# A change to a kernel

A Trainium2 kernel in raw Bass. Each change is traced through the code before it is run; then its result is given, and at the end why.

## The inputs

From the reference program:

~~~python
D_MODEL = 1024
BATCH = 1
SEQ = 256
DEPTH = 2
PLE_DIM = 256
N_EVEN = (DEPTH + 1) // 2
N_ODD = DEPTH // 2
DA_HEADS = 4
DA_HEAD_DIM = 64
DA_V_DIM = 2 * DA_HEAD_DIM
DA_QK_WIDTH = DA_HEADS * 2 * DA_HEAD_DIM
DA_WIDTH = DA_HEADS * DA_V_DIM
HG_HEADS = 4
HG_KDIM = 128
HG_VDIM = 128
HG_KWIDTH = HG_HEADS * HG_KDIM
HG_WIDTH = HG_HEADS * HG_VDIM
HG_CHUNK = 64
DL_HEADS = 16
DL_HEAD_DIM = D_MODEL // DL_HEADS
DL_PAIRS = ((128, 1), (512, 4), (2048, 16))
FFN_DIM = 4 * D_MODEL
ROPE_THETA = 500000.0
ROT_DIM = 64 // 4
ALPHA = (2 * DEPTH) ** 0.25
BETA = (8 * DEPTH) ** -0.25
LN_EPS = 1e-5
Q_BLOCK = 128
GRID_W = 64
CTX_LEN = 256
HEAD_DIM = 64
GLA_HEADS = 4
NA_HEADS = 6
SWA_HEADS = 6
SWA_KV_HEADS = 2
GLA_W = GLA_HEADS * HEAD_DIM
NA_W = NA_HEADS * HEAD_DIM
SWA_W = SWA_HEADS * HEAD_DIM
SWA_KV_W = SWA_KV_HEADS * HEAD_DIM
MIX_WIDTH = GLA_W + NA_W + SWA_W
GLA_RANK = 16
GLA_TAU = 16.0
GLA_CHUNK = 64
NA_KH = 8
NA_KW = 16
NA_QW = 16
NA_CB = NA_KW + NA_QW
def setup_inputs(seed=0):
    out = dict(first_inputs(seed))
    for name, value in second_inputs(seed + 1).items():
        if name != "x":
            out[name + "_2"] = value
    return out
def setup_inputs(seed=0):
    import zlib
    import numpy as np
    out = dict(_drawn_inputs(seed))
    spreads = {}
    factors = {'da_lambda': 8.0,
     'da_subln_g': 8.0,
     'hg_lb_logits': 8.0,
     'hg_norm_g': 8.0,
     'ple_norm_g': 4.135,
     'norm_mix_2': 4.272,
     'norm_ffn_2': 3.006,
     'gla_wa2_f_2': 2.898,
     'gla_norm_2': 8.0,
     'na_rpb_2': 8.0,
     'swa_sink_2': 8.0}
    for name, (base, spread) in spreads.items():
        noise = np.random.default_rng([zlib.crc32(name.encode()), seed]).standard_normal(out[name].shape)
        drawn = base * np.exp(spread * noise) if base else spread * noise
        out[name] = jnp.asarray(drawn.astype(out[name].dtype))
    for name, factor in factors.items():
        out[name] = (out[name] * factor).astype(out[name].dtype)
    return out
~~~

## The kernel

This version passes the check below. Parts that the changes do not touch are left out, as marked.

~~~python
import math
from contextlib import ExitStack
import numpy as np
import concourse.bass as bass
from concourse import mybir
from concourse.alu_op_type import AluOpType as ALU
F32 = mybir.dt.float32
F32R = mybir.dt.float32r
U32 = mybir.dt.uint32
ACT = mybir.ActivationFunctionType
AX = mybir.AxisListType
P = 128
D = 1024
DC = D // P
SEQ = 256
CTX = 256
T2 = CTX + SEQ
NQ = SEQ // P
# ... lines 19 to 21 left out
DFF = 2816
# ... lines 23 to 85 left out
TB = 8
RING, SPLIT = 5, 3
RING_SIDE, SPLIT_SIDE = 2, 2
RING_MOD = 8
MAIN_TILES, MOD_TILES = 410, 96
FFN_PART = 16
DFF_PARTS = [range(0, 8), range(8, 16), range(16, 22)]
# ... lines 93 to 99 stand in the diff
SECOND_CONSTS = ["cos2", "sin2", "rot2", "window", "near"]
LNEXP, EXPTANH = "natural_log_exp_and_others", "exp_and_others"
TABLES = {"exp": (LNEXP, EXPTANH), "ln": (LNEXP,), "tanh": (EXPTANH,), "silu": ("silu_and_others",),
          "sigmoid": ("sigmoid_and_others",)}
BIGNUM = 3.0e38
# ... lines 105 to 110 left out
class Lane:
    def __init__(self, k, eng, lag):
        self.k, self.eng, self.lag = k, eng, lag
        self.clock, self.known, self.parts, self.last = 0.0, {}, [], None
        self.rows_cols = P, P
    def wait_ge(self, signal, mark):
        assert mark.of is signal
        if self.known.get(signal, 0) < mark.n:
            self.eng.wait_ge(signal.sem, mark.n)
            self.known[signal] = mark.n
    def wait_for(self, mark):
        self.wait_ge(mark.of, mark)
    def tick(self, signal, us, *names, by=1, later=0.0):
        self.clock += us
        signal.n += by
        self.last = Mark(signal, signal.n, self.clock + self.lag + later)
        for name in names:
            assert name not in self.k.marks, name
            self.k.marks[name] = self.last
        return signal.sem, by
# ... lines 131 to 136 left out
class Slots:
    def __init__(self, k, ids, state=None, later=(), once=None):
        self.k, self.first, self.later, self.once = k, list(ids), list(later), once
        self.state = {} if state is None else state
    def take(self, lane, name):
        marks = self.k.marks
        def order(i):
            after, turn = self.state.get(i, (None, 0))
            return -1.0 if after is None else marks[after].time if after in marks else math.inf, turn
        while True:
            more = self.once is None or self.once in marks
            ids = self.first + self.later if more else self.first
            at = min(ids, key=order)
            after, _ = self.state.get(at, (None, 0))
            if after is None or after in marks:
                break
            yield [self.state[i][0] for i in ids] + ([] if more else [self.once])
        self.state[at] = name, 1 + max((t for _, t in self.state.values()), default=0)
        if after is not None:
            lane.wait_for((yield after))
        return at
# ... lines 158 to 195 left out
def A_us(n):
    return 0.2 + n / 1200.0
def V_us(n):
    return 0.15 + n / 960.0
def G_us(n):
    return 0.3 + n / 230.0
class Program:
    def __init__(self, nc, ctx, io):
        self.nc, self.io, self.ctx = nc, io, ctx
        self.T, self.A, self.V = Lane(self, nc.tensor, 0.25), Lane(self, nc.scalar, 0.2), Lane(self, nc.vector, 0.12)
        self.G, self.D = Lane(self, nc.gpsimd, 0.2), Lane(self, nc.sync, 0.0)
        self.lanes = [self.T, self.A, self.V, self.G, self.D]
        self.marks, self.bank_of, self.tmp_of, self.sq_of, self.made_in = {}, {}, {}, {}, {}
        self.counter = signal = lambda name: Signal(ctx.enter_context(nc.semaphore(name)))
        self.s_products = signal("products_done")
# ... lines 211 to 215 left out
        self.s_copied, self.s_exps, self.s_squares = signal("products_copied"), signal("exps_done"), signal("squares_done")
        self.s_rstd, self.s_xh, self.s_act = signal("rstd_done"), signal("x_high_done"), signal("scalar_steps")
        self.s_act_bg = signal("scalar_steps_bg")
        self.s_x_done, self.s_xl, self.s_vec = signal("x_done"), signal("x_low_done"), signal("vector_steps")
# ... lines 220 to 229 left out
        self.side = Stream(self, "side", RING_SIDE, SPLIT_SIDE, second_tiles("c", 0) + second_tiles("c", 1))
# ... lines 231 to 245 left out
        self.side.low, self.side.high = (own("low_side", RING_SIDE, TB * P, dt=F32R),
                                         own("high_side", SPLIT_SIDE, TB * P, dt=F32R))
# ... lines 248 to 291 left out
                    self.hidden["ffn", layer] = [sb(s, f"hidden_{n}{layer}", FFN_PART, SEQ, dt=F32R)
                                                 for n in ("high", "low")]
# ... lines 294 to 303 left out
        self.mix = {}
        with ExitStack() as two:
            self.c |= {n: sb(two, "c_" + n, CONST[n].shape[1]) for n in SECOND_CONSTS}
            with ExitStack() as s:
                for layer in range(DEPTH):
                    with ExitStack() as s:
# ... lines 310 to 315 left out
                        with ExitStack() as t:
                            b = lambda n, *shape: sb(t, f"x_{n}{layer}", *shape)
                            m |= late if layer else dict(T=halves(b("scores", 2, 1024)), PT=halves(b("turned", 2, 1024)),
                                                         NB=b("nb", 2, 1024))
# ... lines 320 to 328 left out
            for layer in range(DEPTH):
                m = self.mix["c", layer] = {}
                self.keys_and_values(m, lambda n, *shape: sb(two, f"c_{n}{layer}", *shape))
                m |= dict(end=sb(two, f"c_gla_end{layer}", 4, P))
                if layer == 0:
# ... lines 334 to 341 left out
                                      PT=halves(b("turned", 2, 512)))
                    with ExitStack() as s:
                        self.hidden["c", layer] = [sb(s, f"c_hidden_{n}{layer}", DFF_PART, SEQ, dt=F32R)
                                                   for n in ("high", "low")]
                else:
                    self.recurrence(m, 1, c.small, lambda n, *shape: sb(two, f"c_gla_{n}{layer}", *shape), False)
# ... lines 348 to 354 stand in the diff
    def keys_and_values(self, m, b):
        m |= dict(nk=b("nk", 3, SEQ), sk=b("sk", 1, SEQ), SW=b("swapped", SEQ), V=b("v", 2, 512))
    def recurrence(self, m, n_sets, small, b, outputs=True):
        m |= dict(gk=b("gk", 2, SEQ), z=b("z", 1, SEQ), GV=b("gv", 2, 256), keT=b("keT", 2, P)[:], S=b("state", 3, P)[:])
        m["decay"] = [b(n, SEQ)[:, :] for n in ("log_decay", "sum", "sum_from_end")]
# ... lines 360 to 367 left out
    def tables(self, function):
        if self.loaded not in TABLES[function]:
            self.loaded = TABLES[function][0]
            self.nc.scalar.preload_act_table_set(self.loaded)
            self.A.spend(1.3)
    def add(self, lane, part, rank=0):
        lane.parts.append([part, None, rank])
# ... lines 375 to 404 left out
    for i, half in enumerate((slice(0, DC // 2), slice(DC // 2, DC))):
# ... lines 406 to 427 left out
def sync_tiles(k, st):
    nc, D_ = k.nc, k.D
    n = MAIN_TILES if st.plan is None else len(st.plan)
    if st is k.side:
        D_.wait_for((yield "mod used", MOD_TILES - 1))
# ... lines 433 to 449 left out
def scalar_high(k, st):
    nc, A = k.nc, k.A
    for j in range(MAIN_TILES if st.plan is None else len(st.plan)):
# ... lines 453 to 455 left out
        nc.scalar.copy(st.high[:, j % st.n_split, :], st.ring[:, j % st.n_ring, :]).then_inc(
            *A.tick(st.s_high, A_us(TB * P), (st.name, "high", j)))
def vector_low(k, st):
    nc, V = k.nc, k.V
# ... lines 460 to 473 left out
def products(k, w, names, outs, columns, ks, moving):
    nc, T, st = k.nc, k.T, w.stream
    for i, c in enumerate(ks):
        for key, out, (name, layer, col) in zip(names, outs, columns):
# ... lines 478 to 484 left out
            if c == ks[-1]:
                m.then_inc(*T.tick(k.s_products, 3 * pass_us(n), key, *used))
# ... lines 487 to 496 left out
def product(k, w, key, free, name, layer, col, ks, moving, slots=None, n=SEQ):
    yield from to_begin(k, w, moving(ks[0]))
    b = yield from (slots or w.gemm).take(k.T, free)
    k.bank_of[key] = b
    yield from products(k, w, [key], [k.bank[b][:, 0:n]], [(name, layer, col)], ks, moving)
def rows_product(k, w, keys, frees, name, layer, cols, stationary):
# ... lines 503 to 506 left out
        k.bank_of[key] = yield from w.gemm.take(T, free)
        banks.append(k.bank[k.bank_of[key]])
    for c in range(DC):
        wh, wl, used = yield from weights(k, st, [(name, layer, c, col) for col in cols])
        for i, bank in enumerate(banks):
# ... lines 512 to 517 left out
            if c == DC - 1:
                m.then_inc(*T.tick(k.s_products, 3 * pass_us(n), keys[i], *mine))
# ... lines 520 to 524 left out
def moving_x(k, w, name):
    def get(c):
        k.T.wait_ge(k.s_xl, (yield name(c)))
        return w.XH[:, c, :], w.XL[:, c, :]
    return get
def moving_early(k, tag):
    def get(c):
        k.T.wait_ge(k.s_xl, (yield tag, "early", c))
        return k.early_high[:, c, :], k.early_low[:, c, :]
    return get
def scalar_early(k, w, layer, tag, section, prod):
    nc, A = k.nc, k.A
# ... lines 537 to 539 left out
    for i in range(DC):
        A.wait_ge(k.s_x_done, (yield prod, "added", i))
        if i == 0:
            nc.scalar.copy(k.early_high[:, :, SEQ:EARLY_W], sh).then_inc(
                *A.tick(k.s_xh, 0.25, (tag, "early high", "shift")))
        nc.scalar.activation(k.early_high[:, i, 0:SEQ], w.X[:, i, :], ACT.Copy, scale=w.gs[:, i:i + 1]).then_inc(
            *A.tick(k.s_xh, A_us(SEQ), (tag, "early high", i)))
def vector_early(k, w, layer, tag, section):
    nc, V = k.nc, k.V
    sh = k.mod[:, layer, section:section + DC, w.at].unsqueeze(2).to_broadcast([P, DC, EARLY_W - SEQ])
    V.wait_ge(k.s_xh, (yield tag, "early high", "shift"))
    nc.vector.tensor_tensor(k.early_low[:, :, SEQ:EARLY_W], sh, k.early_high[:, :, SEQ:EARLY_W].bitcast(F32),
                            ALU.subtract).then_inc(*V.tick(k.s_xl, 0.2))
    for i in range(DC):
        V.wait_ge(k.s_xh, (yield tag, "early high", i))
        nc.vector.scalar_tensor_tensor(k.early_low[:, i, 0:SEQ], w.X[:, i, :], w.gs[:, i:i + 1],
                                       k.early_high[:, i, 0:SEQ].bitcast(F32), ALU.mult, ALU.subtract).then_inc(
            *V.tick(k.s_xl, V_us(SEQ), (tag, "early", i)))
def vector_early_copies(k, w, tag, norm, jobs):
    nc, V = k.nc, k.V
    for i, dst in jobs:
        V.wait_ge(k.s_rstd, (yield norm, "rstd"))
        V.wait_ge(k.s_products, (yield tag, "product", i))
# ... lines 563 to 570 stand in the diff
        k.T.wait_ge(k.s_xl, (yield name(c)))
        s = slice(i * P, (i + 1) * P)
        return w.XH[:, c, s], w.XL[:, c, s]
    return get
def x_high(k):
    nc, A, x = k.nc, k.A, k.px
    for i in range(DC):
        A.wait_ge(k.s_xload[i // 4], (yield "x loaded", i // 4))
        nc.scalar.copy(x.XH[:, i, :], x.X[:, i, :]).then_inc(*A.tick(k.s_xh, A_us(SEQ), ("xh", "start", i)))
def x_low(k):
    nc, V, x = k.nc, k.V, k.px
# ... lines 582 to 587 left out
    nc, V = k.nc, k.V
# ... lines 589 to 596 left out
def scalar_setup(k):
    nc, A = k.nc, k.A
# ... lines 599 to 602 left out
    nc.scalar.activation(k.cs[:, :, 0:2], cc.rearrange("p (c s) -> p c s", s=2), ACT.Silu).then_inc(
# ... lines 604 to 608 left out
    for layer in range(DEPTH):
# ... lines 610 to 642 left out
def scalar_modulations(k):
    nc, A = k.nc, k.A
    for layer in range(DEPTH):
        for i in range(MOD_PASSES):
# ... lines 647 to 649 left out
            nc.scalar.copy(k.rows[:, :], k.bank[k.bank_of["rows", layer, i]][:, 0:256]).then_inc(
                *A.tick(k.s_act_bg, A_us(256), ("row", layer, i)))
def vector_modulations(k):
    nc, V = k.nc, k.V
    for layer in range(DEPTH):
        for i in range(MOD_PASSES):
            V.wait_ge(k.s_mod_turned, (yield "mod turned", layer, i))
            bank = k.bank[k.bank_of["mod turned", layer, i]]
            for s in range(2):
                m = k.mod[:, layer, 8 * i:8 * i + 8, s].rearrange("p (j b) -> p j b", b=2)
                turned = bank[:, 0:256].rearrange("p (b j r) -> p j b r", b=2, r=32)[:, :, :, s]
                bias = k.col("b_mod", 48 * layer + 8 * i, 8).rearrange("p (j b) -> p j b", b=2)
                nc.vector.tensor_tensor(m, turned, bias, ALU.add).then_inc(
                    *V.tick(k.s_vec_bg, 0.25, *([("mod", layer, i)] if s else [])))
def rstd(k, mean, out, eps, read, key):
    nc, A = k.nc, k.A
# ... lines 666 to 668 left out
    nc.scalar.activation(out, mean, ACT.Ln, bias=k.c["cols"][:, eps:eps + 1]).then_inc(
        *A.tick(k.s_rstd, A_us(n), read))
    A.wait_ge(k.s_rstd, A.last)
    k.tables("exp")
    nc.scalar.activation(out, out, ACT.Exp, scale=-0.5).then_inc(*A.tick(k.s_rstd, A_us(n), key))
# ... lines 674 to 732 left out
def tensor_turns(k, w, tag, units, banks, Tt):
    nc, T = k.nc, k.T
    for i, u in enumerate(units):
        blocks = blocks_of(u, Tt[i % len(Tt)])
        for j in range(len(u["rows"])):
            T.wait_ge(k.s_scaled, (yield tag, "scaled", i, j))
# ... lines 739 to 751 left out
def tensor_values(k, w, tag, units, banks, PT):
    nc, T = k.nc, k.T
    for one in sets_of(units):
# ... lines 755 to 762 left out
        for kt in range(keys):
            for i in one:
                u, PTi = units[i], PT[i % len(PT)].rearrange("p (a q) -> p a q", q=SEQ)
                k.bank_of[tag, "out", i] = b
                if kt % 2 == 0:
                    T.wait_for((yield tag, "copied", i, kt // 2))
# ... lines 769 to 779 left out
    nc, V = k.nc, k.V
# ... lines 781 to 805 left out
def turned_copies(k, lane, signal, copy, us, tag, u, i, PT, on_scalar):
    for pair in pairs_of(u):
# ... lines 808 to 812 left out
        bank = k.bank[k.bank_of[tag, "turned", i, pair]]
        _, runs = turned_runs(u["blocks"], pair)
        for kt, q0, cols in runs:
            at = (kt % 2) * SEQ + q0
            last = [(tag, "copied", i, pair)] if kt == runs[-1][0] else []
            copy(PT[i % len(PT)][:, kt * SEQ + q0:kt * SEQ + q0 + cols], bank[:, at:at + cols]).then_inc(
                *lane.tick(signal, us(cols), *last))
def vector_normalise(k, w, tag, u, i, Tt):
    nc, V = k.nc, k.V
# ... lines 822 to 837 left out
    if u["diff"]:
        scaled = V.last
        nc.vector.tensor_scalar(rd[:, h:2 * h], rd[:, h:2 * h], k.neglam, None, ALU.mult).then_inc(*V.tick(k.s_vec, 0.15))
        V.wait_ge(k.s_vec, V.last)
        V.wait_ge(k.s_scaled, scaled)
# ... lines 843 to 848 left out
def scalar_attention(k, w, tag, units, Tt, PT):
    nc, A = k.nc, k.A
    n, lag = len(units), len(Tt) // 2
    for step in range(n + lag):
        if step < n:
# ... lines 854 to 863 left out
            if sink is not None:
                k.tables("exp")
                nc.scalar.activation(es[:, 0:j + 1], nm[:, 0:j + 1], ACT.Exp, bias=sink).then_inc(
# ... lines 867 to 869 left out
def scalar_store_high(k, tag, units, high, free):
    nc, A = k.nc, k.A
    for i, u in enumerate(units):
        if u["last"]:
# ... lines 874 to 876 left out
            nc.scalar.copy(high(u["to"]), k.bank[k.bank_of[tag, "out", i]][:, 0:SEQ]).then_inc(
                *A.tick(k.s_xh, A_us(SEQ), (tag, "stored high", i)))
def vector_store_low(k, tag, units, high, low, name):
    nc, V = k.nc, k.V
# ... lines 881 to 887 left out
def tensor_rope(k, w, tag, chunks, rot, source=None):
    nc, T = k.nc, k.T
    for i, dst in chunks:
        T.wait_ge(k.s_copied, (yield source or tag, "copied", i))
# ... lines 892 to 895 left out
        nc.tensor.matmul(k.bank[b][:, 0:SEQ], rot, dst, start=True, stop=True).then_inc(
            *T.tick(k.s_turns, T_us(SEQ, 4), (tag, "turn", i)))
        yield None
def vector_rope(k, w, tag, chunks, cos, sin):
    nc, V = k.nc, k.V
    for i, dst in chunks:
        V.wait_ge(k.s_turns, (yield tag, "turn", i))
        j = yield from w.tmp.take(V, (tag, "rope", i))
        tmp = w.TMP[:, j, :]
        nc.vector.tensor_tensor(tmp, k.bank[k.bank_of[tag, "turn", i]][:, 0:SEQ], sin, ALU.mult).then_inc(
            *V.tick(k.s_vec, V_us(SEQ), (tag, "sin", i)))
        nc.vector.tensor_tensor(dst, dst, cos, ALU.mult).then_inc(*V.tick(k.s_vec, V_us(SEQ)))
        V.wait_ge(k.s_vec, V.last)
        nc.vector.tensor_tensor(dst, dst, tmp, ALU.add).then_inc(*V.tick(k.s_vec, V_us(SEQ), (tag, "rope", i)))
        yield None
def scalar_copies(k, tag, jobs):
    nc, A = k.nc, k.A
    for i, dst, scale, func, after in jobs:
        for name in after:
            A.wait_for((yield name))
        A.wait_ge(k.s_products, (yield tag, "product", i))
        n = dst.shape[1]
        nc.scalar.activation(dst, k.bank[k.bank_of[tag, "product", i]][:, 0:n], func, scale=scale).then_inc(
            *A.tick(k.s_copied, A_us(n), (tag, "copied", i)))
def tensor_rms(k, w, tag, n_parts, n, stat):
    nc, T = k.nc, k.T
    yield tag, "square", n_parts - 1
    for i in range(n_parts):
# ... lines 924 to 927 left out
        nc.tensor.matmul(k.bank[b][:, 0:n], stat, w.SQ[:, k.sq_of[tag, i], 0:n], start=True, stop=True).then_inc(
            *T.tick(k.s_sums, T_us(n, 4), (tag, "sum", i)))
def scalar_rms(k, w, tag, parts, needs, eps, rs):
    nc, A = k.nc, k.A
# ... lines 932 to 942 left out
def vector_rms(k, tag, parts, g, gates, rs, factor=1.0):
    nc, V = k.nc, k.V
    for i, x in enumerate(parts):
        n = math.prod(x.shape[1:])
        V.wait_ge(k.s_rstd, (yield tag, "rstd", i))
# ... lines 948 to 950 left out
        if gates is not None:
            name, gate = gates[i]
            V.wait_ge(k.s_vec, V.last)
            V.wait_for((yield name))
            nc.vector.scalar_tensor_tensor(x, x, factor, gate, ALU.mult, ALU.mult).then_inc(
                *V.tick(k.s_vec, V_us(n), (tag, "normed", i)))
def scalar_mixed(k, tag, parts, high, free):
    nc, A = k.nc, k.A
    for i, x in enumerate(parts):
# ... lines 960 to 962 left out
        nc.scalar.copy(high[i], x).then_inc(*A.tick(k.s_xh, A_us(math.prod(x.shape[1:])), (tag, "high", i)))
def vector_mixed(k, tag, parts, high, low, names):
    nc, V = k.nc, k.V
# ... lines 966 to 969 left out
def vector_residual(k, w, tag, prod, alpha, before, summed):
    nc, V = k.nc, k.V
    rs = w.RS[:, 0, 0:SEQ]
    for i in range(DC):
        V.wait_ge(k.s_products, (yield prod, "product", i))
# ... lines 975 to 977 left out
        nc.vector.scalar_tensor_tensor(x, x, alpha, k.bank[k.bank_of[prod, "product", i]][:, 0:SEQ], ALU.mult,
                                       ALU.add).then_inc(*V.tick(k.s_x_done, V_us(SEQ), (prod, "added", i)))
        if summed and i >= 1:
# ... lines 981 to 984 left out
            nc.vector.tensor_tensor(rs, a, x, ALU.add).then_inc(
# ... lines 986 to 1011 left out
    nc, A = k.nc, k.A
# ... lines 1013 to 1024 left out
    nc, V = k.nc, k.V
# ... lines 1026 to 1078 left out
    nc, A, tag = k.nc, k.A, ("ffn", layer)
# ... lines 1080 to 1082 left out
        k.made_in[tag, i] = w.TMP[:, j, :]
# ... lines 1084 to 1086 left out
    nc, V, tag = k.nc, k.V, ("ffn", layer)
# ... lines 1088 to 1090 left out
        nc.vector.tensor_tensor(t, t, t, ALU.mult).then_inc(*V.tick(k.s_vec, V_us(SEQ), (tag, "made", i)))
def scalar_hidden(k, w, tag, buffers, parts, prod):
    nc, A = k.nc, k.A
# ... lines 1094 to 1102 left out
    nc, V = k.nc, k.V
# ... lines 1104 to 1126 left out
    nc, A = k.nc, k.A
# ... lines 1128 to 1149 left out
def vector_embedding(k, w, layer):
    nc, V = k.nc, k.V
    pT, ph, pl, e = k.p[layer]
    tag, rs = ("ple", layer), w.RS[:, 1, 0:SEQ]
# ... lines 1154 to 1183 left out
    nc, A, tag = k.nc, k.A, ("gate", layer)
# ... lines 1185 to 1191 left out
    nc, V = k.nc, k.V
# ... lines 1193 to 1205 left out
    nc, A, tag = k.nc, k.A, ("gate", layer)
# ... lines 1207 to 1211 left out
    nc, V, tag = k.nc, k.V, ("gate", layer)
# ... lines 1213 to 1217 left out
    nc, A, n = k.nc, k.A, SEQ
# ... lines 1219 to 1223 left out
    A, n = k.A, SEQ
# ... lines 1225 to 1227 left out
    nc, V = k.nc, k.V
# ... lines 1229 to 1247 left out
    nc, A = k.nc, k.A
# ... lines 1249 to 1258 left out
    nc, A = k.nc, k.A
# ... lines 1260 to 1274 left out
    nc, V = k.nc, k.V
# ... lines 1276 to 1313 left out
    nc, A = k.nc, k.A
# ... lines 1315 to 1329 left out
def tensor_hgrn(k, half):
# ... lines 1331 to 1335 left out
    S, V_ = k.hgrn_S, k.HV
# ... lines 1337 to 1388 left out
def vector_hgrn(k, half):
    nc, V = k.nc, k.V
    n_chunks, tag = SEQ // CH, ("hgrn", half)
    (lf, *_), _, _, dc = hgrn_part(k, half)
    AT, S = lf.rearrange("p (a t) -> p a t", t=P), k.hgrn_S
# ... lines 1394 to 1402 left out
    for c in range(n_chunks - 1):
# ... lines 1404 to 1407 left out
        for h in range(2):
            add, state = bs[:, h * P:(h + 1) * P], S[:, 2 * half + h, :, :]
# ... lines 1410 to 1416 left out
        before = V.last
def scalar_hgrn(k, half):
    nc, A = k.nc, k.A
# ... lines 1420 to 1427 left out
    nc, V = k.nc, k.V
# ... lines 1429 to 1435 left out
def vector_modulate(k, w, layer, tag, section, after):
    nc, V = k.nc, k.V
    sh = k.mod[:, layer, section:section + DC, w.at]
    for x in after:
        V.wait_for((yield x))
    V.wait_ge(k.s_vec, (yield tag, "gains"))
    for step in range(DC + 2):
        if step < DC:
            V.wait_ge(k.s_rstd, (yield tag, "rstd"))
            j = k.tmp_of[tag, step] = yield from w.tmp.take(V, (tag, "x", step))
            nc.vector.scalar_tensor_tensor(w.TMP[:, j, :], w.X[:, step, :], w.gs[:, step:step + 1], w.RS[:, 0, 0:SEQ],
                                           ALU.mult, ALU.mult).then_inc(*V.tick(k.s_vec, V_us(SEQ), (tag, "scaled", step)))
        i = step - MODULATE_LAG[w.name]
        if 0 <= i < DC:
            V.wait_ge(k.s_xh, (yield tag, "high", i))
            nc.vector.scalar_tensor_tensor(w.XL[:, i, :], w.TMP[:, k.tmp_of[tag, i], :], sh[:, i:i + 1],
                                           w.XH[:, i, :].bitcast(F32), ALU.add, ALU.subtract).then_inc(
                *V.tick(k.s_xl, V_us(SEQ), (tag, "x", i)))
MODULATE_LAG = {"x": 2, "c": 1}
def scalar_modulate(k, w, layer, tag, section, free):
    nc, A = k.nc, k.A
    sh = k.mod[:, layer, section:section + DC, w.at]
    for name in free:
        A.wait_for((yield name))
    for i in range(DC):
        A.wait_ge(k.s_vec, (yield tag, "scaled", i))
        nc.scalar.activation(w.XH[:, i, :], w.TMP[:, k.tmp_of[tag, i], :], ACT.Identity, bias=sh[:, i:i + 1]).then_inc(
            *A.tick(k.s_xh, A_us(SEQ), (tag, "high", i)))
def vector_gated_residual(k, w, prod, layer, gate, before):
    nc, V = k.nc, k.V
# ... lines 1466 to 1470 left out
        nc.vector.scalar_tensor_tensor(w.X[:, i, :], k.bank[k.bank_of[prod, "product", i]][:, 0:SEQ],
                                       k.mod[:, layer, gate + i, w.at:w.at + 1], w.X[:, i, :], ALU.mult,
                                       ALU.add).then_inc(*V.tick(k.s_x_done, V_us(SEQ), (prod, "added", i)))
        yield None
def scalar_square_sums(k, w, prod, tag):
    nc, A = k.nc, k.A
# ... lines 1477 to 1485 left out
def vector_square_sums(k, w, tag):
    nc, V = k.nc, k.V
    rs = w.RS[:, 0, 0:SEQ]
# ... lines 1489 to 1511 left out
def tensor_gla(k, w, layer):
    nc, T, m_ = k.nc, k.T, k.mix[w.name, layer]
    tag, p = gla_tag(w, layer), ("gla p", w.name, layer)
    z, V_, keT, S = m_["z"], m_["GV"], m_["keT"], m_["S"]
    outputs = has_outputs(w, layer)
    T.wait_ge(k.s_wa2, (yield "wa2 loaded", layer))
    T.wait_for((yield p, "copied", 8))
# ... lines 1519 to 1526 left out
    for i, (d, pair) in enumerate(GLA_UNITS):
# ... lines 1528 to 1554 left out
        for part in range(NQ):
            T.wait_ge(k.s_copied, (yield ("gla V", w.name, layer), "copied", part))
# ... lines 1557 to 1586 left out
        for n, c in enumerate(order):
            if n == 0 and w.name == "c":
                continue
            if n == 0:
                T.wait_ge(k.s_vec, (yield gla_tag(k.pc, layer)(i), "state", CHUNKS - 1))
                state = k.mix["c", layer]["end"][:, i, :]
            else:
                T.wait_ge(k.s_vec, (yield tag(i), "state", n - 1))
                state = S[:, n - 1, :]
# ... lines 1596 to 1602 left out
def vector_gla_decays(k, w, layer):
    nc, V, m_ = k.nc, k.V, k.mix[w.name, layer]
    ch, tag, p = chunked_cols, gla_tag(w, layer), ("gla p", w.name, layer)
    outputs, kT = has_outputs(w, layer), m_["gk"]
    for i, (d, pair) in enumerate(GLA_UNITS):
# ... lines 1608 to 1626 left out
        nc.vector.tensor_tensor(ch(la), ch(b), ch(b)[:, :, edge].to_broadcast([P, CHUNKS, CH]), ALU.subtract).then_inc(
            *V.tick(k.s_vec, V_us(SEQ), (tag(i), "edge")))
        V.wait_for((yield p, "copied", 2 + pair))
# ... lines 1630 to 1641 left out
        V.wait_ge(k.s_copied, (yield p, "copied", pair))
# ... lines 1643 to 1646 left out
def scalar_gla_decays(k, w, layer):
    nc, A, m_ = k.nc, k.A, k.mix[w.name, layer]
    tag, outputs, n_sets = gla_tag(w, layer), has_outputs(w, layer), len(m_["sets"])
    for i, (d, pair) in enumerate(GLA_UNITS):
# ... lines 1651 to 1657 left out
        nc.scalar.activation(la, k.bank[k.bank_of[tag(i), "logits"]][:, 0:SEQ], ACT.Identity,
                             bias=k.col("ba", (layer * 2 + d) * 2 + pair)).then_inc(
# ... lines 1660 to 1665 left out
        nc.scalar.activation(b, b, ACT.Ln, bias=k.c["cols"][:, 2:3]).then_inc(
# ... lines 1667 to 1695 left out
def vector_gla(k, w, layer):
    nc, V, m_ = k.nc, k.V, k.mix[w.name, layer]
    tag, outputs, S = gla_tag(w, layer), has_outputs(w, layer), m_["S"]
    for i, (d, pair) in enumerate(GLA_UNITS):
# ... lines 1700 to 1716 left out
        for n, c in enumerate(steps):
# ... lines 1718 to 1723 left out
            if n == 0 and w.name == "c":
                nc.vector.tensor_copy(to, add).then_inc(*V.tick(k.s_vec, V_us(P), (tag(i), "state", n)))
            else:
                if n == 0:
                    state = k.mix["c", layer]["end"][:, i, :]
                    V.wait_ge(k.s_vec, (yield gla_tag(k.pc, layer)(i), "state", CHUNKS - 1))
                else:
                    state = S[:, n - 1, :]
                    V.wait_ge(k.s_vec, before)
                nc.vector.scalar_tensor_tensor(to, state, one["decay"][:, c:c + 1], add, ALU.mult, ALU.add).then_inc(
                    *V.tick(k.s_vec, V_us(P), (tag(i), "state", n), *last))
            before = V.last
        if outputs and d == 1:
            V.wait_ge(k.s_act, (yield tag(pair), "out"))
            V.wait_ge(k.s_values, (yield tag(i), "sums"))
            dst = o[:, pair, :]
            nc.vector.tensor_tensor(dst, dst, k.bank[k.bank_of[tag(i), "out"]][:, 0:SEQ], ALU.add).then_inc(
                *V.tick(k.s_vec, V_us(SEQ), (tag(i), "out")))
def scalar_gla(k, w, layer):
    nc, A, m_ = k.nc, k.A, k.mix[w.name, layer]
    tag, outputs, keT = gla_tag(w, layer), has_outputs(w, layer), m_["keT"]
    for i, (d, pair) in enumerate(GLA_UNITS):
# ... lines 1746 to 1748 left out
        nc.scalar.copy(keT, k.bank[k.bank_of[tag(i), "turn"]][:, 0:SEQ].rearrange("p (a f) -> p a f", f=P)).then_inc(
            *A.tick(k.s_act, A_us(SEQ), (tag(i), "k turned")))
        if outputs and d == 0:
            A.wait_ge(k.s_values, (yield tag(i), "sums"))
            nc.scalar.copy(m_["o"][:, pair, :], k.bank[k.bank_of[tag(i), "out"]][:, 0:SEQ]).then_inc(
# ... lines 1754 to 1774 left out
def vector_swap(k, w, layer, after):
    nc, V, m_ = k.nc, k.V, k.mix[w.name, layer]
# ... lines 1777 to 1779 left out
    V.wait_ge(k.s_copied, (yield ("att p", w.name, layer), "copied", 21))
# ... lines 1781 to 1783 left out
def mix_units(k, w, layer):
# ... lines 1785 to 1791 left out
    for kind in (1, 0):
        for h in range(6):
# ... lines 1794 to 1796 left out
            if kind == 0:
# ... lines 1798 to 1801 left out
                if near:
                    bias_needs = [("near bias", layer, h), over]
                    bias = [m_["NB"][:, h % 2, qt * 512:(qt + 1) * 512] for qt in range(NQ)]
            else:
# ... lines 1806 to 1813 left out
                bias = [window[:, qt, :] for qt in range(NQ)]
# ... lines 1815 to 1862 left out
    for layer in range(DEPTH):
# ... lines 1864 to 1875 left out
        yield from tensor_ffn(k, w, layer, lambda c, layer=layer: (("ln1", layer), "x", c))
        yield from tensor_embedding(k, w, layer)
        yield from tensor_gate(k, w, layer, lambda c, layer=layer: (("ln2", layer), "x", c))
    for layer in range(DEPTH):
# ... lines 1880 to 1882 left out
    for layer in range(DEPTH):
        yield from tensor_second(k, k.pc, layer)
def tensor_second(k, w, layer):
    T, path = k.T, w.name
    x = lambda c: (("n2", path, layer, "mix"), "x", c)
    early = EARLY.get((path, layer, "mix"), 0)
# ... lines 1889 to 1912 left out
    x = lambda c: (("n2", path, layer, "ffn"), "x", c)
    tag, early = ("swi", path, layer), EARLY.get((path, layer, "ffn"), 0)
    for n, part in enumerate(DFF_PARTS):
        for col in part:
            for name, weight, free in (("gate", "w_gate_2", "silu"), ("up", "w_up_2", "made")):
                if col < early:
                    yield from product(k, w, (tag, name, "product", col), (tag, free, col), weight, layer, col, range(DC),
                                       moving_early(k, ("n2", path, layer, "ffn")), w.early[layer], EARLY_W)
                else:
                    yield from product(k, w, (tag, name, "product", col), (tag, free, col), weight, layer, col, range(DC),
                                       moving_x(k, w, x))
        moving = hidden_parts(k, tag, k.hidden[path, layer], part[0])
        key = ("swiglu", path, layer), n
        for i in range(DC):
# ... lines 1927 to 1974 stand in the diff
                                       ALU.mult).then_inc(*V.tick(k.s_vec, V_us(SEQ), (tag, "silu", i)))
        V.wait_ge(k.s_vec, V.last)
        V.wait_ge(k.s_products, (yield tag, "up", "product", i))
        nc.vector.scalar_tensor_tensor(t, t, 0.5, k.bank[k.bank_of[tag, "up", "product", i]][:, 0:SEQ], ALU.mult,
                                       ALU.mult).then_inc(*V.tick(k.s_vec, V_us(SEQ), (tag, "made", i)))
def scalar_gla_gates(k, w, layer, after):
    nc, A, tag = k.nc, k.A, ("gla p", w.name, layer)
    for i in range(2):
        for name in after:
            A.wait_for((yield name))
        A.wait_ge(k.s_products, (yield tag, "product", 6 + i))
        k.tables("tanh")
        nc.scalar.activation(k.mix[w.name, layer]["gg"][:, i, :], k.bank[k.bank_of[tag, "product", 6 + i]][:, 0:SEQ],
                             ACT.Tanh, scale=0.5).then_inc(*A.tick(k.s_copied, A_us(SEQ), (tag, "tanh", i)))
def vector_gla_gates(k, w, layer):
    nc, V, tag = k.nc, k.V, ("gla p", w.name, layer)
    for i in range(2):
        V.wait_ge(k.s_copied, (yield tag, "tanh", i))
        g = k.mix[w.name, layer]["gg"][:, i, :]
        nc.vector.scalar_tensor_tensor(g, g, 1.0, k.bank[k.bank_of[tag, "product", 6 + i]][:, 0:SEQ], ALU.add,
                                       ALU.mult).then_inc(*V.tick(k.s_vec, V_us(SEQ), (tag, "copied", 6 + i)))
# ... lines 1996 to 2009 left out
    for layer in range(DEPTH):
# ... lines 2011 to 2014 left out
    for layer in range(DEPTH):
        k.marks["wa2 loaded", layer] = G.last
    yield None
def vector_final(k, w):
    nc, V = k.nc, k.V
    for i in range(DC):
        V.wait_ge(k.s_rstd, (yield ("final",), "rstd"))
# ... lines 2022 to 2041 left out
        units.append(dict(after=[], needs=[("ev", "rope", h), ("ev", "rope", 4 + h)], bias_needs=["constants"], scores=sc, diff=True,
                          first=True, last=True, at=slice(0, P), v_needs=[("evV", "copied", i) for i in range(NQ)], to=h,
                          near=None, v=lambda kt, h=h: k.eV[:, kt, h * P:(h + 1) * P]))
# ... lines 2045 to 2054 left out
        units.append(dict(after=[], needs=[("od", "rope", c), ("od", "rope", DC + c)], bias_needs=[("loaded", "dilated")],
                          scores=[(rows, parts)], diff=False, first=h % 2 == 0, last=h % 2 == 1, at=r,
                          v_needs=[("odV", "copied", 2 * (h // 8) + i) for i in range(NQ)], to=c, near=None,
                          v=lambda kt, h=h: k.oV[:, kt, h * HD:(h + 1) * HD]))
    return units
def scalar_da_out(k, units):
    nc, A = k.nc, k.A
    for i, u in enumerate(units):
        A.wait_ge(k.s_values, (yield "da", "values", i))
        nc.scalar.copy(k.da_o[:, i, :], k.bank[k.bank_of["da", "out", i]][:, 0:SEQ]).then_inc(
            *A.tick(k.s_act, A_us(SEQ), ("da", "stored", i)))
def after_first(jobs, names):
    return [(i, dst, scale, func, names) for i, dst, scale, func in jobs]
def load_stream(k, tiles):
    assert tiles >= MAIN_TILES + MOD_TILES
# ... lines 2070 to 2077 left out
class Pace:
    def __init__(self, k, done, plan, late, rank):
        self.k, self.done, self.plan, self.late, self.rank = k, done, plan, late, rank
    def __add__(self, n):
        return Pace(self.k, self.done, self.plan, self.late + n, self.rank + n)
    def __call__(self):
        now, due = self.k.T.clock, 0.0
        for (t0, n0), (t1, n1) in zip(self.plan, self.plan[1:]):
# ... lines 2086 to 2093 stand in the diff
    k.add(T, tensor_products(k, x), 1)
    mods = Pace(k, lambda: len(k.mod_blocks) / TB, MOD_PLAN, -3, 3)
    side = Pace(k, lambda: len(k.side.blocks) / TB, SIDE_PLAN, -6, 5)
    k.add(T, tensor_modulations(k), mods)
    k.add(T, tensor_contexts(k), side + 1)
    k.add(A, scalar_high(k, k.main), split_ahead(k, k.main, -1, 2))
    k.add(V, vector_low(k, k.main), split_ahead(k, k.main, -1, 2))
    k.add(A, scalar_high(k, k.side), side)
    k.add(V, vector_low(k, k.side), side)
# ... lines 2103 to 2111 left out
    jobs = [(i, dst, QSCALE if i < 4 else 1.0, ACT.Copy) for i, dst in qk]
# ... lines 2113 to 2127 left out
    rs = [x.RS[:, i, :] for i in range(2)]
# ... lines 2129 to 2136 left out
    for half in range(2):
# ... lines 2138 to 2145 left out
        gate = [(("hg", "ready"), k.hg[:, 2 * half:2 * half + 2, :])]
# ... lines 2147 to 2153 left out
    for layer in range(DEPTH):
# ... lines 2155 to 2190 left out
        k.add(V, vector_gate(k, x, layer, lambda i, t=ln2: (t, "biased", i)), 1)
# ... lines 2192 to 2197 left out
    for w, rank in ((x, 0), (c, side)):
# ... lines 2199 to 2211 left out
    assert [x for tile in k.side.plan for x in tile] == k.side.blocks
    k.split = MAIN_TILES
def second(k, w, layer, rank, free):
    A, V = k.A, k.V
    path = w.name
    tag = ("n2", path, layer, "mix")
    after = [(("n2", path, layer - 1, "ffn"), "x", DC - 1)] if layer else []
    k.add(V, vector_gains(k, w, layer, "norm_mix", 0, tag, after), rank + 2)
    if (path, layer, "mix") in EARLY:
# ... lines 2221 to 2223 left out
    k.add(V, vector_modulate(k, w, layer, tag, 0, [("mod", 1, MOD_PASSES - 1)] if path == "c" else []), rank)
# ... lines 2225 to 2228 left out
    tag = ("n2", path, layer, "ffn")
    out = ("out", path, layer)
    k.add(V, vector_gated_residual(k, w, (out, 0), layer, 16, lambda i: []), rank)
    gated(k, w, (out, 1), layer, 16, tag, rank, lambda i: [((out, 0), "added", i)])
    k.add(V, vector_gains(k, w, layer, "norm_ffn", 24, tag, [(("n2", path, layer, "mix"), "x", DC - 1)]), rank + 2)
# ... lines 2234 to 2244 stand in the diff
    k.add(V, vector_hidden(k, w, s, hidden, DFF_PARTS), rank + 1)
    n = len(DFF_PARTS)
    for i in range(n - 1):
        k.add(V, vector_gated_residual(k, w, (prod, i), layer, 40, lambda j: []), rank)
    gated(k, w, (prod, n - 1), layer, 40, ("n2", path, 1, "mix") if layer == 0 else ("final",), rank)
def gated(k, w, prod, layer, gate, tag, rank, before=lambda i: []):
    k.add(k.V, vector_gated_residual(k, w, prod, layer, gate, before), rank)
# ... lines 2252 to 2272 left out
def mixers(k, w, layer, rank):
# ... lines 2274 to 2280 left out
    copies, early = {"gla p": [], "att p": []}, []
# ... lines 2282 to 2318 left out
    rs = [w.RS[:, i, 0:SEQ] for i in range(2)]
# ... lines 2320 to 2404 left out
~~~

## The check

Each version is built for the chip and then run in the instruction-level simulator with its race detector on. The run must end, and the outputs must be finite and agree with the reference within bounds. A version can fail by a data race, a semaphore race, a deadlock, NaN or inf, wrong values, a read of memory that it has not written, or a refusal by the build. The simulator fills memory that was never written with NaN and refuses most reads of bytes that still belong to an earlier tile.

## Change 1, to the kernel above

~~~diff
--- before.py
+++ after.py
@@ -93,7 +93,7 @@
 DFF_PART = 8
 ODD_SLOTS = 4
 X_PART = 10496
-EARLY = {("x", 0, "ffn"): 2, ("x", 1, "mix"): 3, ("x", 1, "ffn"): 2}
+EARLY = {("x", 1, "mix"): 3, ("x", 1, "ffn"): DFF // P}
 EARLY_W = SEQ + 2
 GLOBAL_CONSTS = ["ident", "meanD", "mean64", "before", "after", "cols"]
 ROPE_CONSTS = ["cos1", "sin1", "rot1", "mean128"]
@@ -348,7 +348,7 @@
         self.bank = [ctx.enter_context(nc.psum_tensor(f"bank{i}", [P, 512], F32)) for i in range(8)]
         state = {}
         x.gemm, x.banks, x.wide = (Slots(self, ids, state) for ids in ((0, 1), (5, 6, 7), (5, 6, 7, 0, 1)))
-        x.early = [Slots(self, ids, state) for ids in ((0, 1, 5, 6), (2, 3, 4, 5, 6))]
+        x.early = [Slots(self, ids, state) for ids in ((0, 1, 5, 6), range(7))]
         x.attention = [Slots(self, ids, state, (0, 1), (("att V", "x", layer), "product", NQ - 1))
                        for layer, ids in enumerate(((5, 6, 7), range(2, 8)))]
         c.gemm = c.banks = c.wide = Slots(self, (2, 3, 4), state)
@@ -563,8 +563,8 @@
         bank = k.bank[k.bank_of[tag, "product", i]]
         nc.vector.tensor_tensor(dst, bank[:, 0:SEQ], w.RS[:, 0, 0:SEQ], ALU.mult).then_inc(*V.tick(k.s_vec, V_us(SEQ)))
         V.wait_ge(k.s_vec, V.last)
-        nc.vector.tensor_scalar(dst, dst, bank[:, SEQ:SEQ + 1], None, ALU.add).then_inc(
-            *V.tick(k.s_vec, 0.3, (tag, "copied", i)))
+        nc.vector.tensor_tensor(dst, dst, bank[:, SEQ:SEQ + 1].to_broadcast([P, SEQ]), ALU.add).then_inc(
+            *V.tick(k.s_vec, V_us(SEQ), (tag, "copied", i)))
         yield None
 def stationary_x(k, w, name):
     def get(c, i):
@@ -1927,48 +1927,60 @@
             yield from product(k, w, (key, "product", i), (key, "added", i), "w_down_2", layer, i, part, moving)
 def scalar_silu(k, w, layer):
     nc, A, tag = k.nc, k.A, ("swi", w.name, layer)
-    for i in range(EARLY.get((w.name, layer, "ffn"), 0)):
-        half, made = early_places(w, i)
-        k.made_in[tag, i] = made
-        A.wait_ge(k.s_vec, (yield tag, "silu", i))
-        k.tables("tanh")
-        nc.scalar.activation(made, half, ACT.Tanh).then_inc(*A.tick(k.s_copied, A_us(SEQ), (tag, "tanh", i)))
-    for i in range(EARLY.get((w.name, layer, "ffn"), 0), DFF // P):
+    for i in range(DFF // P):
         A.wait_ge(k.s_products, (yield tag, "gate", "product", i))
         j = yield from w.tmp.take(A, (tag, "hidden", i))
         k.made_in[tag, i] = w.TMP[:, j, :]
         k.tables("tanh")
         nc.scalar.activation(w.TMP[:, j, :], k.bank[k.bank_of[tag, "gate", "product", i]][:, 0:SEQ], ACT.Tanh,
                              scale=0.5).then_inc(*A.tick(k.s_copied, A_us(SEQ), (tag, "tanh", i)))
-def early_places(w, i):
-    return w.RS[:, 1, i * SEQ:(i + 1) * SEQ], w.SQ[:, i, SEQ:2 * SEQ]
-def vector_early_gated(k, w, layer):
+def shift_of(w, i, side):
+    return w.SQ[:, 1, SEQ + 2 * i + side:SEQ + 2 * i + side + 1]
+def scalar_early_silu(k, w, layer):
+    nc, A, tag = k.nc, k.A, ("swi", w.name, layer)
+    for i in range(EARLY[w.name, layer, "ffn"]):
+        for side, name in enumerate(("gate", "up")):
+            A.wait_ge(k.s_products, (yield tag, name, "product", i))
+            bank = k.bank[k.bank_of[tag, name, "product", i]]
+            nc.scalar.copy(shift_of(w, i, side), bank[:, SEQ:SEQ + 1]).then_inc(
+                *A.tick(k.s_copied, 0.22, (tag, name, "shift", i)))
+            if side == 0:
+                A.wait_ge(k.s_vec, (yield tag, "gate scaled", i))
+                A.wait_ge(k.s_copied, (yield tag, name, "shift", i))
+                t = k.made_in[tag, i]
+                k.tables("silu")
+                nc.scalar.activation(t, t, ACT.Silu, bias=shift_of(w, i, side)).then_inc(
+                    *A.tick(k.s_copied, A_us(SEQ), (tag, "silu", i)))
+def vector_early_gate(k, w, layer):
     nc, V, tag = k.nc, k.V, ("swi", w.name, layer)
-    rs = w.RS[:, 0, 0:SEQ]
     for i in range(EARLY[w.name, layer, "ffn"]):
-        half, made = early_places(w, i)
         V.wait_ge(k.s_rstd, (yield ("n2", w.name, layer, "ffn"), "rstd"))
         V.wait_ge(k.s_products, (yield tag, "gate", "product", i))
-        bank = k.bank[k.bank_of[tag, "gate", "product", i]]
-        nc.vector.tensor_tensor(half, bank[:, 0:SEQ], rs, ALU.mult).then_inc(*V.tick(k.s_vec, V_us(SEQ)))
-        V.wait_ge(k.s_vec, V.last)
-        nc.vector.tensor_scalar(half, half, bank[:, SEQ:SEQ + 1], 0.5, ALU.add, ALU.mult).then_inc(
-            *V.tick(k.s_vec, 0.3, (tag, "silu", i)))
+        V.wait_ge(k.s_copied, (yield tag, "gate", "shift", i))
+        t = k.made_in[tag, i] = w.TMP[:, (yield from w.tmp.take(V, (tag, "hidden", i))), :]
+        nc.vector.tensor_tensor(t, k.bank[k.bank_of[tag, "gate", "product", i]][:, 0:SEQ], w.RS[:, 0, 0:SEQ],
+                                ALU.mult).then_inc(*V.tick(k.s_vec, V_us(SEQ), (tag, "gate scaled", i)))
         yield None
-        V.wait_ge(k.s_copied, (yield tag, "tanh", i))
-        V.wait_ge(k.s_vec, (yield tag, "silu", i))
-        nc.vector.scalar_tensor_tensor(made, made, 1.0, half, ALU.add, ALU.mult).then_inc(*V.tick(k.s_vec, V_us(SEQ)))
-        V.wait_ge(k.s_vec, V.last)
+def vector_early_up(k, w, layer):
+    nc, V, tag = k.nc, k.V, ("swi", w.name, layer)
+    for i in range(EARLY[w.name, layer, "ffn"]):
+        up = w.RS[:, 1, i % 2 * SEQ:(i % 2 + 1) * SEQ]
+        V.wait_ge(k.s_rstd, (yield ("n2", w.name, layer, "ffn"), "rstd"))
         V.wait_ge(k.s_products, (yield tag, "up", "product", i))
-        bank = k.bank[k.bank_of[tag, "up", "product", i]]
-        nc.vector.tensor_tensor(half, bank[:, 0:SEQ], rs, ALU.mult).then_inc(*V.tick(k.s_vec, V_us(SEQ)))
-        V.wait_ge(k.s_vec, V.last)
-        nc.vector.scalar_tensor_tensor(made, half, bank[:, SEQ:SEQ + 1], made, ALU.add, ALU.mult).then_inc(
+        V.wait_ge(k.s_copied, (yield tag, "up", "shift", i))
+        if i >= 2:
+            V.wait_ge(k.s_vec, (yield tag, "made", i - 2))
+        nc.vector.tensor_tensor(up, k.bank[k.bank_of[tag, "up", "product", i]][:, 0:SEQ], w.RS[:, 0, 0:SEQ],
+                                ALU.mult).then_inc(*V.tick(k.s_vec, V_us(SEQ), (tag, "up scaled", i)))
+        V.wait_ge(k.s_vec, (yield tag, "up scaled", i))
+        V.wait_ge(k.s_copied, (yield tag, "silu", i))
+        t = k.made_in[tag, i]
+        nc.vector.scalar_tensor_tensor(t, up, shift_of(w, i, 1), t, ALU.add, ALU.mult).then_inc(
             *V.tick(k.s_vec, V_us(SEQ), (tag, "made", i)))
         yield None
 def vector_gated(k, w, layer):
     nc, V, tag = k.nc, k.V, ("swi", w.name, layer)
-    for i in range(EARLY.get((w.name, layer, "ffn"), 0), DFF // P):
+    for i in range(DFF // P):
         V.wait_ge(k.s_copied, (yield tag, "tanh", i))
         t = k.made_in[tag, i]
         nc.vector.scalar_tensor_tensor(t, t, 1.0, k.bank[k.bank_of[tag, "gate", "product", i]][:, 0:SEQ], ALU.add,
@@ -2086,8 +2098,8 @@
             if now >= t0:
                 due = n0 + (n1 - n0) * min(1.0, (now - t0) / (t1 - t0))
         return self.late if self.done() < due else self.rank
-MOD_PLAN = [(0, 0), (120, 16), (200, 48), (385, 72), (440, MOD_TILES)]
-SIDE_PLAN = [(480, 0), (840, 35), (1300, 94), (1530, 110)]
+MOD_PLAN = [(0, 0), (120, 16), (180, 48), (385, 72), (430, MOD_TILES)]
+SIDE_PLAN = [(480, 0), (600, 11), (725, 23), (835, 40), (960, 50), (995, 66), (1200, 80), (1285, 97), (1380, 100), (1520, 110)]
 def emit(k):
     T, A, V, G, D_ = k.T, k.A, k.V, k.G, k.D
     x, c = k.px, k.pc
@@ -2234,11 +2246,14 @@
     if (path, layer, "ffn") in EARLY:
         k.add(A, scalar_early(k, w, layer, tag, 24, (out, 1)), rank)
         k.add(V, vector_early(k, w, layer, tag, 24), rank)
-        k.add(V, vector_early_gated(k, w, layer), rank)
-    k.add(V, vector_modulate(k, w, layer, tag, 24, []), rank)
-    k.add(A, scalar_modulate(k, w, layer, tag, 24, []), rank)
-    k.add(A, scalar_silu(k, w, layer), rank + 1)
-    k.add(V, vector_gated(k, w, layer), rank + 1)
+        k.add(A, scalar_early_silu(k, w, layer), rank + 1)
+        k.add(V, vector_early_gate(k, w, layer), rank + 1)
+        k.add(V, vector_early_up(k, w, layer), rank + 1)
+    else:
+        k.add(V, vector_modulate(k, w, layer, tag, 24, []), rank)
+        k.add(A, scalar_modulate(k, w, layer, tag, 24, []), rank)
+        k.add(A, scalar_silu(k, w, layer), rank + 1)
+        k.add(V, vector_gated(k, w, layer), rank + 1)
     s, hidden = ("swi", path, layer), k.hidden[path, layer]
     prod = ("swiglu", path, layer)
     k.add(A, scalar_hidden(k, w, s, hidden, DFF_PARTS, prod), rank + 1)
~~~

### Trace

1. Hunks in order.
 - `EARLY` drops `("x", 0, "ffn")` and sets `("x", 1, "ffn")` to `DFF // P` = 22.
 - `x.early[1]` becomes banks 0 to 6.
 - `vector_early_copies` adds PSUM column 256 through a broadcast `tensor_tensor`.
 - `scalar_silu` and `vector_gated` lose their early parts and run 0 to 21.
 - New `shift_of` puts scalars in `SQ[:, 1, 256 + 2i + side]`. `scalar_early_silu`, `vector_early_gate` and `vector_early_up` use `TMP`, both halves of `RS[:, 1]`, and signals `s_copied` and `s_vec`.
 - Both pacing plans change.
 - `second` puts modulate, silu and gated in an `else`.

2. Layer 0, path x, ffn. `early` is now 0 in `tensor_second`, so all 22 columns use `moving_x`. The `else` adds `vector_modulate`, which makes `(tag, "x", c)`, and `scalar_silu`/`vector_gated`, which make "tanh", "silu" and "made" for all i. `product` frees gate banks on "silu" and up banks on "made", and both are marked. The layer 1 `after = [(("n2", path, 0, "ffn"), "x", DC - 1)]` is still marked.

3. Layer 1, path x: is a mark lost when modulate goes? `col < early` holds for 0 to 21, so every gate and up product uses `moving_early`. The printed users of `("n2", path, 1, "ffn")` include "rstd", "early high" and "early", all still made. Final-stage waits are partly left out and nothing is assumed about them. Path c has no `EARLY` entry and takes the `else`.

4. `vector_early_copies`: in0 `dst` is SBUF and in1 is one PSUM tensor, a column repeated 256 times. The Trainium skill's PSUM page allows a VectorE instruction one PSUM tensor input, so the new form is legal. `V.wait_ge(k.s_vec, V.last)` orders the in-place read after the write. The new gate and up multiplies also have one PSUM input each, with `RS` in SBUF.

5. Run i = 0. T ends gate product 0, 258 columns, which fits a 512-column bank. A waits on it and copies column 256 to `SQ[:, 1, 256]`. V waits rstd, product and `(tag, "gate", "shift", 0)`, and only then reads the bank. A and V therefore never share that bank at once. V writes `t` in TMP and marks "gate scaled". A waits on "gate scaled" and on its own "shift" increment, then runs Silu with the shift as bias. That wait covers the same-engine read of a fresh scalar.

6. Up half, i = 0. A copies column 256 to `SQ[:, 1, 257]` after the up product. V waits `(tag, "up", "shift", 0)`, multiplies into `RS[:, 1, 0:256]`, waits "up scaled" and "silu", then computes `(up + shift) * t`. Arithmetic: silu(gate·r + shift) · (up·r + shift), matching the removed 0.5·(1 + tanh(h/2)) form.

7. Middle and last trips. For i = 2, `RS[:, 1, 0:256]` is reused after `(tag, "made", 0)`, whose instruction read it. For i = 21 the half is 1 and the wait is "made" 19. The last shift is column 256 + 43 = 299. The old code used `SQ[:, i, SEQ:2 * SEQ]` for i up to 1 and `RS[:, 1, ...]` up to 512, so both ranges exist.

8. Can a bank be overwritten too soon? A gate bank is free at "silu": A waited for V's read, and its own shift copy was waited for. An up bank is free at "made": V waited for the shift copy, and "made" follows the scaled read by a wait. `take` makes T wait on that mark. All the groups share `state`, so 0 to 6 are arbitrated with gemm and with path c's 2, 3, 4.

9. Do early products starve the matmul that yields rstd? Up to seven banks can be held before rstd exists. `x.banks` is (5, 6, 7), and bank 7 is outside `range(7)`. If the sum uses that group, bank 7 remains. If the side path were to pause on 2, 3, 4, it would resume after "silu" or "made". The exact sum lines are left out.

10. TMP and ordering. `vector_early_gate` takes a slot under `(tag, "hidden", i)`, the name `scalar_silu` used. "hidden" i needs up i, and T issues gate i, up i, then gate i+1, so an older slot can always finish. `made_in` is set before the "gate scaled" mark that A yields on. A's order is gate shift, silu, up shift. Neither needs a later gate product, so no cycle forms across the parts.

11. Shift copies can now run before rstd, while squares use SQ. The printed reader is `w.SQ[:, k.sq_of[tag, i], 0:n]`. For the norm over X, `rs` is `0:SEQ` wide, and shifts start at column 256, so there is no overlap if the squares are also `SEQ` wide. The writer is left out. Could a 512-wide mixer square still be read? The gate product needs "added", which needs the out products, the normed mixer output and its sums. Matmuls complete in program order, so A's wait on `s_products` covers that read.

12. `RS[:, 0, 0:SEQ]` is read by gate and up until i = 21. The final squares reuse it after `(prod, 2)` residuals, whose down products need hidden 16 to 21, hence "made" 21. Early buffers: scalar_early for ffn follows `(out, 1)` "added", later on T than the mix early products.

13. Tables. `k.tables("silu")` and the Silu are emitted with no yield between, so no other part can switch the set. `TABLES` already has the key, and `scalar_setup` uses Silu. The bias and scalar operands are [P, 1].

14. Pace plans only return a rank. They are increasing in time and count and end at 96 and 110 as before. Waits still come from marks, so order changes alone cannot remove one. Whether every reused SBUF region's wait survives the new order lies partly in omitted lines.

15. Weighing. No printed line shows a missing wait, a wrong value or an illegal operand. The riskiest new access is the shift copy into `SQ[:, 1, 256:300]` before rstd. The `0:SEQ` extent of the norm work and the `s_products` wait close it as far as printed. The next risk is bank starvation, eased by bank 7. The forecast is a pass.

Verdict before the run: it passes the check (chance of passing: 77 in 100).

### Result

The version passed the check. It also gave the right result on a Trainium2 chip.

## Why change 1 passed

A near version failed with a data race:

~~~text
PsumBankConflict: PSUM bank conflict (core 0): Activation READ(bank6) and the earlier DVE READ(bank6) both use PSUM bank 6, partitions 0-31, and nothing orders them: the earlier instruction is DVE instruction #2195 and engine Activation is only synchronized with DVE instructions through #2193.
Prior Instruction I-22655 : DVE TensorTensor out=[dt.float32@RSx_set+512:[[1024, 128], [1, 256]]] in=[dt.float32@bank6_set:[[512, 128], [1, 256]], dt.float32@RSx_set:[[1024, 128], [1, 256]]] op=AluOpType.mult  update:S[vector_steps]++1
[cut]
~~~

From that version to this one:

~~~diff
--- before.py
+++ after.py
@@ -1957,4 +1957,5 @@
         V.wait_ge(k.s_rstd, (yield ("n2", w.name, layer, "ffn"), "rstd"))
         V.wait_ge(k.s_products, (yield tag, "gate", "product", i))
+        V.wait_ge(k.s_copied, (yield tag, "gate", "shift", i))
         t = k.made_in[tag, i] = w.TMP[:, (yield from w.tmp.take(V, (tag, "hidden", i))), :]
         nc.vector.tensor_tensor(t, k.bank[k.bank_of[tag, "gate", "product", i]][:, 0:SEQ], w.RS[:, 0, 0:SEQ],
@@ -1967,4 +1968,5 @@
         V.wait_ge(k.s_rstd, (yield ("n2", w.name, layer, "ffn"), "rstd"))
         V.wait_ge(k.s_products, (yield tag, "up", "product", i))
+        V.wait_ge(k.s_copied, (yield tag, "up", "shift", i))
         if i >= 2:
             V.wait_ge(k.s_vec, (yield tag, "made", i - 2))
@@ -1972,5 +1974,4 @@
                                 ALU.mult).then_inc(*V.tick(k.s_vec, V_us(SEQ), (tag, "up scaled", i)))
         V.wait_ge(k.s_vec, (yield tag, "up scaled", i))
-        V.wait_ge(k.s_copied, (yield tag, "up", "shift", i))
         V.wait_ge(k.s_copied, (yield tag, "silu", i))
         t = k.made_in[tag, i]
@@ -2098,6 +2099,6 @@
                 due = n0 + (n1 - n0) * min(1.0, (now - t0) / (t1 - t0))
         return self.late if self.done() < due else self.rank
-MOD_PLAN = [(0, 0), (120, 16), (200, 48), (385, 72), (440, MOD_TILES)]
-SIDE_PLAN = [(480, 0), (840, 35), (1300, 94), (1530, 110)]
+MOD_PLAN = [(0, 0), (120, 16), (180, 48), (385, 72), (430, MOD_TILES)]
+SIDE_PLAN = [(480, 0), (600, 11), (725, 23), (835, 40), (960, 50), (995, 66), (1200, 80), (1285, 97), (1380, 100), (1520, 110)]
 def emit(k):
     T, A, V, G, D_ = k.T, k.A, k.V, k.G, k.D
~~~

The place that needs an explicit order is column 256 of the early gate and up banks. ScalarE reads it with `nc.scalar.copy(shift_of(w, i, side), bank[:, SEQ:SEQ + 1])`, while VectorE reads columns 0 to 255 of the same bank. Both start from the same product mark, so that mark alone leaves them unordered.

The near version ran into this. Its message names a DVE `TensorTensor` from `bank6_set` into `RSx_set+512`, which is the "up scaled" multiply for an even `i`. It reports an Activation read of bank6 as unordered with it. That read is likely the up shift copy, since the message does not print it.

There, `V.wait_ge(k.s_copied, (yield tag, "up", "shift", i))` stood after the multiply. It ordered the later read of the SBUF scalar but not the bank. The passing version moves it ahead of the multiply and adds `V.wait_ge(k.s_copied, (yield tag, "gate", "shift", i))` for the gate bank.

The deciding rule comes from the message and from the Trainium skill's page on PSUM: two engines on one bank and quadrant must be ordered, even when both only read and their columns differ. The changed pacing plans only change ranks and supply no wait.

The trace in hindsight. The forecast was right, and by the real cause. Steps 5 and 6 decided it: V waits for the gate and up shift marks before it reads each bank, and step 8 carries this on to the reuse of the banks. Recounted: the last shift is column 256 + 2·21 + 1 = 299, and `i` = 21 waits for "made" 19.

Steps 3, 9, 11 and 14 rested partly on left-out lines: the final waits, the bank group of the sum, the writer of the squares, and SBUF reuse. The simulator pass settles these for the simulated schedule; the right result on the chip is a separate observation.

The last step ranked the `SQ` columns as riskiest, while the near run failed at the shared PSUM bank, which steps 5 and 6 had found ordered in this version. The gate pair without its wait is not run separately.

To carry over. When a change makes ScalarE and VectorE both read one PSUM bank after the same matmul, check that one engine waits for the other's read before its own, even for disjoint columns; a wait placed only before the use of the copied scalar is too late.
